# A change to a kernel

A Trainium2 kernel in Tile. Each change is traced through the code before it is run; then its result is given, and at the end why.

## The inputs

From the reference program:

~~~python
D_MODEL = 1024
BATCH = 1
SEQ = 256
DEPTH = 1
HEAD_DIM = 64
DIL_GROUPS = ((128, 1), (512, 4), (2048, 16))
A_HEADS_PER_GROUP = 4
A_HEADS = A_HEADS_PER_GROUP * len(DIL_GROUPS)
A_OUT = A_HEADS_PER_GROUP * HEAD_DIM
B_HEADS = 4
B_V_DIM = 2 * HEAD_DIM
B_OUT = B_HEADS * B_V_DIM
C_HEADS = 4
C_OUT = C_HEADS * HEAD_DIM
IDX_HEADS = 8
IDX_DIM = 64
TOPK_MAX = 256
D_FF = 2816
NUM_BUCKETS = 32
MAX_DISTANCE = 2048
BIAS_HEADS = A_HEADS + B_HEADS + C_HEADS
Q_BLOCK = 128
RMS_EPS = 1e-6
A_QKV_COLS = 3 * A_HEADS * HEAD_DIM
B_QK_COLS = 4 * B_HEADS * HEAD_DIM
B_V_COLS = B_HEADS * B_V_DIM
C_COLS = C_HEADS * HEAD_DIM + 2 * HEAD_DIM
IDX_COLS = IDX_HEADS * IDX_DIM + IDX_DIM + IDX_HEADS
GATE_COLS = 3 * D_MODEL
N_IN = A_QKV_COLS + B_QK_COLS + B_V_COLS + C_COLS + IDX_COLS + GATE_COLS
CTX_LEN = 256
GRID_W = 64
HY_WIDTH = 512
HY_BANDS = 16
HY_EMB = 2 * HY_BANDS + 1
HY_FILTER_ORDER = 64
HY_DECAY_TARGET = 1e-2
HY_DECAY_SHORT = 0.3
HY_DECAY_LONG = 1.5
def setup_inputs(seed=0):
    out = dict(first_inputs(seed))
    for name, value in second_inputs(seed + 1).items():
        if name != "x":
            out[name + "_2"] = value
    return out
def setup_inputs(seed=0):
    import zlib
    import numpy as np
    out = dict(_drawn_inputs(seed))
    spreads = {}
    factors = {'diff_lambda': 3.464,
     'hy_conv_b_2': 3.187,
     'hy_ffn_b1_2': 4.201,
     'hy_ffn_b2_2': 2.736,
     'hy_freq_2': 7.518,
     'rw_ln_b_2': 7.163}
    for name, (base, spread) in spreads.items():
        noise = np.random.default_rng([zlib.crc32(name.encode()), seed]).standard_normal(out[name].shape)
        drawn = base * np.exp(spread * noise) if base else spread * noise
        out[name] = jnp.asarray(drawn.astype(out[name].dtype))
    for name, factor in factors.items():
        out[name] = (out[name] * factor).astype(out[name].dtype)
    return out
~~~

## The kernel

This version passes the check below. Parts that the changes do not touch are left out, as marked.

~~~python
import math
from contextlib import ExitStack
import numpy as np
import concourse.bacc as bacc
import concourse.bass as bass
import concourse.tile as tile
from concourse import mybir
from concourse.bass_utils import run_bass_kernel_spmd as _run
F32 = mybir.dt.float32
F32R = mybir.dt.float32r
I32 = mybir.dt.int32
ALU = mybir.AluOpType
AF = mybir.ActivationFunctionType
AX = mybir.AxisListType
T = 256
D = 1024
KC = 8
DFF = 2816
# ... lines 19 to 23 left out
C_A, C_BQK, C_BV, C_C, C_IDX, C_GATE = 0, 2304, 3328, 3840, 4224, 4808
HYW = 512
RW0 = 1536
G2 = 3328
# ... lines 28 to 34 stand in the diff
               ("rk", 4), ("hyb", 4), ("n1pre", 8), ("qkg", 6), ("dnorm", 1), ("freq", 1), ("b1", 1),
               ("b2", 1)):
    PP_COLS[_n] = (_o, _o + _w)
    _o += _w
PP_W = _o
def _shape_constants():
    f32 = np.float32
    c = {}
    c["ident"] = np.eye(128, dtype=f32)
# ... lines 44 to 49 left out
    oh = np.zeros((32, 384), f32)
    for i in range(384):
        oh[bucket[max(dist[i], 0)], i] = 1.0
    c["onehot"] = oh
# ... lines 54 to 108 left out
    A = {}
# ... lines 110 to 112 left out
        A[name] = nc.dram_tensor(name, tuple(arr.shape), F32, kind="ExternalInput").ap()
# ... lines 114 to 141 left out
def _body(nc, tc, ctx, A, out):
    V, S, G, PE = nc.vector, nc.scalar, nc.gpsimd, nc.tensor
    PSUM = bass.MemoryType.PSUM
    keep = ctx.enter_context(tc.tile_pool(name="keep", bufs=1))
    small = ctx.enter_context(tc.tile_pool(name="small", bufs=4))
    dense = ctx.enter_context(ExitStack())
    hpool = dense.enter_context(tc.tile_pool(name="hpool", bufs=1))
    wraw = dense.enter_context(tc.tile_pool(name="wraw", bufs=4))
    wsp = dense.enter_context(tc.tile_pool(name="wsp", bufs=2))
    psM = ctx.enter_context(tc.tile_pool(name="psM", bufs=4, space=PSUM))
    psT = ctx.enter_context(tc.tile_pool(name="psT", bufs=2, space=PSUM))
    psX = ctx.enter_context(tc.tile_pool(name="psX", bufs=2, space=PSUM))
    dram = ctx.enter_context(tc.tile_pool(name="dram", bufs=1, space=bass.MemoryType.DRAM))
    def consts(name, shape, src=None, eng=None):
        t = keep.tile(list(shape), F32, name=name)
        (eng or S).dma_start(t, src if src is not None else A[name])
        return t
    xt = []
    for t in range(2):
        x_t = keep.tile([128, D], F32, name=f"x{t}")
        nc.sync.dma_start(x_t, A["x"][t * 128:(t + 1) * 128, :])
        xt.append(x_t)
    ident = consts("ident", [128, 128])
    pp = consts("pp", [128, PP_W])
    def P(name, i=0, n=1):
        a = PP_COLS[name][0]
        return pp[:, a + i:a + i + n]
    def bcast_row(pool, name, src, eng=None, **kw):
        n = src.shape[-1]
# ... lines 171 to 184 stand in the diff
            else:
                V.tensor_tensor(q, y, y, op=ALU.mult)
                V.tensor_tensor(q, q, h, op=ALU.mult)
            V.scalar_tensor_tensor(r if it == 2 else y, q, -1.5, y, op0=ALU.add, op1=ALU.mult)
        return r
    def mean_sq(x_ap, junk):
        ss = small.tile([128, 1], F32, name="ssq")
        n = x_ap.shape[-1]
        S.activation(junk, x_ap, AF.Square, scale=1.0 / math.sqrt(n), accum_out=ss)
        return ss
# ... lines 195 to 204 stand in the diff
    def wsplit(src, a, b):
        raw = wraw.tile([128, 1024], F32, name="wraw")
        rv = raw[:, :a * b].rearrange("p (a b) -> p a b", a=a)
        nc.sync.dma_start(rv, src.rearrange("(k p) n -> p k n", p=128))
        wh = wsp.tile([128, 1024], F32R, name="wh")[:, :a * b].rearrange("p (a b) -> p a b", a=a)
        wl = wsp.tile([128, 1024], F32R, name="wl")[:, :a * b].rearrange("p (a b) -> p a b", a=a)
        split(wh, wl, rv)
        return [(wh[:, j, :], wl[:, j, :]) for j in range(a)]
    def proj_tok(hT, w, kc, n0, n):
        hh, hl = hT
        ps = [psM.tile([128, 512], F32, name="mm")[:, :n] for _ in range(2)]
        for k0 in range(0, kc, 2):
            parts = wsplit(w[k0 * 128:(k0 + 2) * 128, n0:n0 + n], 2, n)
            for j, (wh, wl) in enumerate(parts):
                k = k0 + j
                for t in range(2):
                    sl = slice(t * 128, (t + 1) * 128)
                    PE.matmul(ps[t], hh[:, k, sl], wh, start=(k == 0), stop=False)
                    PE.matmul(ps[t], hh[:, k, sl], wl, start=False, stop=False)
                    PE.matmul(ps[t], hl[:, k, sl], wh, start=False, stop=(k == kc - 1))
        return ps
    def proj_feat_acc(o, parts, hT, k0, bank0):
        hh, hl = hT
        for j, (wh, wl) in enumerate(parts):
# ... lines 229 to 236 left out
    def proj_feat(hT, w, n0, n, take):
        mm = [psM.tile([128, 512], F32, name="mm") for _ in range((n + 255) // 256)]
# ... lines 239 to 248 left out
    def norm_T(xn, xs, gain_bc):
        hh, hl = new_hT()
        for t in range(2):
            rs = rsqrt(mean_sq(xs[t], xn[t]), 128, 1, 1e-6)
# ... lines 253 to 256 left out
    def ffn(xs, gain, wg, wu, wd, hooks):
        with ExitStack() as fx:
            tmp = fx.enter_context(tc.tile_pool(name="ffn_t", bufs=2))
            big = fx.enter_context(tc.tile_pool(name="ffn_b", bufs=1))
            gbc = bcast_row(tmp, "gbc", gain, bufs=1)
            nk = DFF // 128
            hid = big.tile([128, nk, T], F32, name="hid")
            hf = hid.rearrange("p a b -> p (a b)")
            hT = norm_T([hf[:, t * D:(t + 1) * D] for t in range(2)], xs, gbc)
            hooks.get(-1, lambda: None)()
            for n0 in range(0, DFF, 256):
                mm = [psM.tile([128, 512], F32, name="mm") for _ in range(2)]
# ... lines 269 to 274 left out
                S.activation(th, mm[0], AF.Tanh, scale=0.5)
                V.scalar_tensor_tensor(th, th, 1.0, mm[0], op0=ALU.add, op1=ALU.mult)
                V.tensor_tensor(hf[:, n0 * 2:n0 * 2 + 512], th, mm[1], op=ALU.mult)
                hooks.get(n0 // 256, lambda: None)()
            acc = [[psM.tile([128, 512], F32, name="mm") for _ in range(2)] for _ in range(2)]
            for k0 in range(0, nk, 2):
                fh = tmp.tile([128, 2, T], F32R, name="fh")
                fl = tmp.tile([128, 2, T], F32R, name="fl")
                split(fh, fl, hid[:, k0:k0 + 2, :])
                for j in range(2):
                    k = k0 + j
                    (wh, wl), = wsplit(wd[k * 128:(k + 1) * 128, :], 1, D)
                    for t in range(2):
                        sl = slice(t * 128, (t + 1) * 128)
                        for nh in range(2):
                            ns = slice(nh * 512, nh * 512 + 512)
                            PE.matmul(acc[t][nh], fh[:, j, sl], wh[:, ns], start=(k == 0), stop=False)
                            PE.matmul(acc[t][nh], fh[:, j, sl], wl[:, ns], start=False, stop=False)
                        for nh in range(2):
                            ns = slice(nh * 512, nh * 512 + 512)
                            PE.matmul(acc[t][nh], fl[:, j, sl], wh[:, ns], start=False, stop=(k == nk - 1))
            for t in range(2):
# ... lines 297 to 302 stand in the diff
            with tc.tile_pool(name="at_n", bufs=1) as nt:
# ... lines 304 to 325 stand in the diff
            dl = bcast_row(tmp, "dl", A["diff_lambda"].rearrange("a b -> (a b)"), bufs=1)
            dp = tmp.tile([128, 2, 64], F32, name="dp", bufs=1)
            dlv = dl.rearrange("p (a b c) -> p a b c", a=2, b=2)
            V.tensor_tensor(dp, dlv[:, :, 0, :], dlv[:, :, 1, :], op=ALU.mult)
# ... lines 330 to 335 left out
            gqk = tmp.tile([128, 3], F32, name="gqk", bufs=1)
            gv = P("qkg", 0, 6).rearrange("p (a b) -> p a b", b=2)
            V.scalar_tensor_tensor(gqk, gv[:, :, 0], 0.125, gv[:, :, 1], op0=ALU.mult, op1=ALU.mult)
            dump("hmixT", hT[0].bitcast(F32).rearrange("p a b -> p (a b)"))
# ... lines 340 to 348 stand in the diff
                return ap.unsqueeze(2).to_broadcast([ap.shape[0], ap.shape[1], n])
            def scaled(dst, ps, rs):
                V.tensor_tensor(v3(dst), v3(ps), bc(rs, 64), op=ALU.mult)
            tcount = [0]
            def evac_copy(dst, src):
                tcount[0] += 1
                if tcount[0] % 2:
# ... lines 356 to 395 stand in the diff
                S.activation(lg, lg, AF.Exp, bias=nm, accum_out=sm)
                ri = small.tile([128, 1], F32, name="ri")
                V.reciprocal(ri, sm)
# ... lines 399 to 410 stand in the diff
                nk = 128 * (t + 1)
                sl = slice(t * 128, (t + 1) * 128)
                acc = tmp.tile([128, 256], F32, name="isc")[:, :nk]
                for i in range(4):
                    hs = (i, i + 2) if i < 2 else (i + 2, i + 4)
                    r = slice((i % 2) * 64, (i % 2) * 64 + 64)
                    ps = psX.tile([128, 2, 256], F32, name="px")
                    for j, h in enumerate(hs):
                        PE.matmul(ps[:, j, :nk], qiT[r, h // 2, sl], kiT[r, :nk], start=True, stop=True)
                    rl = tmp.tile([128, 2, 256], F32, name="rl")
                    S.activation(rl[:, :, :nk], ps[:, :, :nk], AF.Relu, scale=0.125)
                    for j, h in enumerate(hs):
                        V.scalar_tensor_tensor(acc, rl[:, j, :nk], wi[:, t, h:h + 1],
                                               causal[:, 256 - nk:] if h == 0 else acc,
                                               op0=ALU.mult, op1=ALU.add)
                for r in range(8):
                    m8 = small.tile([128, 8], F32, name="m8")
                    V.max(m8, acc)
                    V.match_replace(acc, m8, acc, GONE)
                V.tensor_scalar(acc, acc, -2e38, NEG, op0=ALU.is_gt, op1=ALU.mult)
                for e in range(2):
                    ps = psX.tile([128, 2, 256], F32, name="px")
                    r = slice(e * 64, e * 64 + 64)
                    for pr in range(2):
                        PE.matmul(ps[:, pr, :nk], cqT[r, pr, sl], ckT[r, :nk], start=True, stop=True)
                    for pr in range(2):
                        h = 2 * pr + e
                        lg = tmp.tile([128, 768], F32, name="lgs")[:, :nk]
# ... lines 439 to 469 stand in the diff
                for h in range(4):
                    r = slice((h % 2) * 64, (h % 2) * 64 + 64)
                    ps = psX.tile([128, 2, 256], F32, name="px")
                    for m in range(2):
                        PE.matmul(ps[:, m, :nk], bqT[r, m * 2 + h // 2, sl], bkT[r, m * 2 + h // 2, :nk],
                                  start=True, stop=True)
                    ws = []
                    for m in range(2):
                        lg = tmp.tile([128, 768], F32, name="lgs")[:, :nk]
# ... lines 479 to 486 stand in the diff
                    V.scalar_tensor_tensor(l0, l1, r1, l0, op0=ALU.mult, op1=ALU.add)
                    po = psX.tile([128, 512], F32, name="px")[:, :128]
                    pv(l0, nk // 128, lambda j: bv[:, j, h * 128:h * 128 + 128], po)
# ... lines 490 to 550 stand in the diff
                for h in range(4):
                    lg = tmp.tile([128, 768], F32, name="lgs")[:, :3 * nk]
                    mx = small.tile([128, 3], F32, name="mx3")
                    for g in range(3):
                        hd = g * 4 + h
                        r = slice((hd % 2) * 64, (hd % 2) * 64 + 64)
                        ps = psX.tile([128, 512], F32, name="px")
                        PE.matmul(ps[:, :nk], aqT[r, hd // 2, sl], akT[r, hd // 2, :nk], start=True, stop=True)
                        V.tensor_tensor_reduce(lg[:, g * nk:(g + 1) * nk], ps[:, :nk], bias_of(t, hd, nk),
# ... lines 560 to 575 stand in the diff
                dump(f"oC{t}", oC[t])
            yT = new_hT()
            for t in range(2):
                sl = slice(t * 128, (t + 1) * 128)
                transposes(lambda j0, k, ps: split(yT[0][:, j0:j0 + k, sl], yT[1][:, j0:j0 + k, sl], ps), y[t], KC)
            for nh in range(2):
                ns = slice(nh * 512, nh * 512 + 512)
                po = proj_tok(yT, A["w_out"], KC, nh * 512, 512)
                for t in range(2):
                    V.scalar_tensor_tensor(xs[t][:, ns], po[t], 0.5, xs[t][:, ns], op0=ALU.mult, op1=ALU.add)
    mfm = keep.tile([128, 2, 2, KC], F32, name="mfm")
    mrows = dram.tile([12, 512], F32, name="mrows")
    def modulation(side, blocks):
        with ExitStack() as fx:
            tmp = fx.enter_context(tc.tile_pool(name="md_t", bufs=1, side=side))
# ... lines 591 to 593 left out
            S.activation(th, cr, AF.Tanh, scale=0.5)
            V.tensor_scalar(th, th, 0.5, 0.5, op0=ALU.mult, op1=ALU.add)
            V.tensor_tensor(cr, cr, th, op=ALU.mult)
            pt = psT.tile([128, 4, 128], F32, name="tr")
            PE.transpose(pt[:, 0, :16], cr, ident[:16, :16])
# ... lines 599 to 603 left out
            for b in blocks:
# ... lines 605 to 608 left out
                ps = psX.tile([128, 512], F32, name="px")
# ... lines 610 to 622 left out
                pt = psT.tile([128, 4, 128], F32, name="tr")
# ... lines 624 to 635 left out
    def norm_mod_T(tmp, xs, r, hT=None, tag="nm_u"):
        hh, hl = hT or new_hT()
        for t in range(2):
            xn = tmp.tile([128, D], F32, name="xn")
            rs = rsqrt(mean_sq(xs[t], xn), 128, 1, 1e-6)
            V.tensor_scalar(xn, xs[t], rs, None, op0=ALU.mult)
            sl = slice(t * 128, (t + 1) * 128)
            def put(j0, k, ps):
                u = tmp.tile([128, 4, 128], F32, name="nm_u", tag=tag)
                for j in range(k):
                    c = j0 + j
                    V.tensor_scalar(u[:, j, :], ps[:, j, :], mfm[:, r, 0, c:c + 1], mfm[:, r, 1, c:c + 1],
                                    op0=ALU.mult, op1=ALU.add)
                split(hh[:, j0:j0 + k, sl], hl[:, j0:j0 + k, sl], u)
# ... lines 650 to 676 left out
    def mix_take(c, z, j):
        def take(ci, ps):
            zz, jj = z(ci), j + ci
            V.tensor_scalar(zz, ps, c["mu01"][:, jj:jj + 1], None, op0=ALU.mult)
            V.scalar_tensor_tensor(zz[:, 1:T], ps[:, 0:T - 1], P("mu", jj), zz[:, 1:T], op0=ALU.mult, op1=ALU.add)
            V.scalar_tensor_tensor(zz[:, 0:T - 1], ps[:, 1:T], P("mu", 14 + jj), zz[:, 0:T - 1],
                                   op0=ALU.mult, op1=ALU.add)
        return take
    def rwkv(rp, c, zr, zk, zv, zl, S0):
# ... lines 686 to 695 left out
            ps = psT.tile([128, 4, 128], F32, name="tr")
# ... lines 697 to 705 left out
        ssp = psX.tile([128, 512], F32, name="px")
# ... lines 707 to 710 left out
        rs = rsqrt(ssp[:, 0:16], 128, 16, 1e-24, op=ALU.max)
        rst_ = psT.tile([128, 4, 128], F32, name="tr")
# ... lines 713 to 718 left out
        for p2 in range(2):
            ps = psX.tile([128, 2, T], F32, name="px")
# ... lines 721 to 729 left out
        AR, TB, W = {}, {}, {}
# ... lines 731 to 733 left out
        psY = [psM.tile([128, 512], F32, name="mm") for _ in range(2)] if emit else None
# ... lines 735 to 743 left out
                ps = psX.tile([128, 4, HT], F32, name="px")
# ... lines 745 to 750 left out
                ps = psX.tile([128, 4, HT], F32, name="px")
# ... lines 752 to 804 left out
                        ps = psX.tile([128, 512], F32, name="px")[:, :4 * w].rearrange("p (q w) -> p q w", w=w)
# ... lines 806 to 823 left out
                ps = psT.tile([128, 512], F32, name="tr")
# ... lines 825 to 835 left out
                    ps = psT.tile([128, 4, 128], F32, name="tr")
# ... lines 837 to 843 left out
        mx = rp.tile([128, 32, 32], F32, name="mx", tag="sq")
# ... lines 845 to 877 left out
        ps = psX.tile([128, 16, 32], F32, name="px")
# ... lines 879 to 887 left out
        ps = psX.tile([128, 16, 32], F32, name="px")
# ... lines 889 to 921 left out
                pu = psT.tile([128, 512], F32, name="tr")
# ... lines 923 to 932 left out
            pz = psT.tile([128, 512], F32, name="tr")
# ... lines 934 to 942 left out
                ps = psX.tile([128, 4, 128], F32, name="px")
# ... lines 944 to 962 left out
        G.tensor_tensor(kms, kms, zr, op=ALU.mult)
# ... lines 964 to 966 left out
    def context_states(side):
        with ExitStack() as fx:
            tmp = fx.enter_context(tc.tile_pool(name="cx_t", bufs=1, side=side))
            c = rw_consts(tmp)
            zk = tmp.tile([128, 4, T], F32, name="zk")
            zv = tmp.tile([128, 4, T], F32, name="zv")
            zl = tmp.tile([128, T], F32, name="zl")
            with tc.tile_pool(name="cx_p", bufs=1, side=side) as t2:
                cx = [t2.tile([128, D], F32, name=f"ctx{t}") for t in range(2)]
                for t in range(2):
                    S.dma_start(cx[t], A["ctx_2"][t * 128:(t + 1) * 128, :])
                hT = norm_mod_T(t2, cx, 1, [t2.tile([128, KC, T], F32R, name=nm) for nm in ("chh", "chl")])
                w = A["w_in_2"]
                proj_feat(hT, w, RW0 + 512, 512, mix_take(c, lambda i: zk[:, i, :], 4))
                proj_feat(hT, w, RW0 + 1024, 512, mix_take(c, lambda i: zv[:, i, :], 8))
                proj_feat(hT, w, RW0 + 1536, 128, mix_take(c, lambda i: zl, 12))
            rp = fx.enter_context(tc.tile_pool(name="cx", bufs=1, side=side))
            S_, _, _, _ = rwkv(rp, c, None, zk, zv, zl, None)
            for d in range(2):
                dump(f"Sctx{d}", S_[d].rearrange("p a b c -> p (a b c)"))
                S.dma_start(Sctx[d], S_[d].rearrange("p a b c -> p (a b c)"))
    def load_kc(pool, name, src, kc, eng=None):
# ... lines 989 to 1007 left out
                ps = psX.tile([128, 512], F32, name="px")
# ... lines 1009 to 1035 left out
                p0 = psX.tile([128, 512], F32, name="px")
                PE.matmul(p0, h2[:, sl], w3[:, 0:512], start=True, stop=True)
                p1 = psX.tile([128, 512], F32, name="px")
# ... lines 1039 to 1047 left out
            psn = psX.tile([128, 512], F32, name="px")
# ... lines 1049 to 1053 left out
                ps = psX.tile([128, 512], F32, name="px")
# ... lines 1055 to 1060 left out
            ps = psX.tile([128, 512], F32, name="px")
# ... lines 1062 to 1069 left out
            def take(ci, ps):
                z, j = u[i][:, ci, :], i * 4 + ci
                S.activation(z, ps, AF.Identity, scale=P("convw", 12 + j), bias=P("convb", j))
                V.scalar_tensor_tensor(z[:, 1:T], ps[:, 0:T - 1], P("convw", j), z[:, 1:T],
                                       op0=ALU.mult, op1=ALU.add)
                V.scalar_tensor_tensor(z[:, 0:T - 1], ps[:, 1:T], P("convw", 24 + j), z[:, 0:T - 1],
                                       op0=ALU.mult, op1=ALU.add)
# ... lines 1077 to 1080 left out
        G.tensor_tensor(z, u[2], u[1], op=ALU.mult)
        zt = tmp.tile([128, 2, HYW], F32, name="zt", tag="u1")
        for t in range(2):
            ps = psM.tile([128, 512], F32, name="mm")
# ... lines 1085 to 1090 left out
            zf = [psM.tile([128, 512], F32, name="mm") for _ in range(2)]
# ... lines 1092 to 1104 left out
        for p2 in range(2):
            ps = psM.tile([128, 2, T], F32, name="mm")
# ... lines 1107 to 1121 left out
        for nh in range(2):
# ... lines 1123 to 1125 left out
    def mixer2(xs, spec, dft, spx):
# ... lines 1127 to 1131 left out
        with ExitStack() as fx:
            with ExitStack() as f2:
# ... lines 1134 to 1150 left out
                rp = f2.enter_context(tc.tile_pool(name="rw", bufs=1))
# ... lines 1152 to 1180 left out
                bon = psX.tile([128, 512], F32, name="px")
# ... lines 1182 to 1190 left out
                    pg = psX.tile([128, 512], F32, name="px")
# ... lines 1192 to 1242 left out
    def moe(xs):
        with ExitStack() as fx:
# ... lines 1245 to 1250 left out
            with ExitStack() as f2:
# ... lines 1252 to 1269 left out
                for t in range(2):
                    sl = slice(t * 128, (t + 1) * 128)
                    rs = rsqrt(mean_sq(xs[t], h2[t]), 128, 1, 1e-6)
# ... lines 1273 to 1276 left out
                    ps = psX.tile([128, 512], F32, name="px")
                    for k in range(KC):
                        PE.matmul(ps[:, :NE], h2T[:, k, sl], rw[:, k, :], start=(k == 0), stop=(k == KC - 1))
                    mx = small.tile([128, 1], F32, name="mx")
# ... lines 1281 to 1286 left out
                    pt = psT.tile([128, 4, 128], F32, name="tr")
# ... lines 1288 to 1298 left out
                on = t1.tile([NE, T], F32, name="on")
# ... lines 1300 to 1303 left out
                pt = psT.tile([128, 4, 128], F32, name="tr")
# ... lines 1305 to 1313 left out
                    ps = psX.tile([128, 512], F32, name="px")
# ... lines 1315 to 1321 left out
                for t in range(2):
                    V.tensor_tensor(ph[:, t], ph[:, t], aff[:, t, :].unsqueeze(2).to_broadcast([128, NE, CAP]), op=ALU.mult)
                    for e0 in range(0, NE, 4):
                        pt = psT.tile([128, 4, 128], F32, name="tr")
# ... lines 1326 to 1331 left out
            acc = [[psM.tile([128, 512], F32, name="mm") for _ in range(2)] for _ in range(2)]
# ... lines 1333 to 1337 left out
            for e in range(NE):
# ... lines 1339 to 1341 left out
                    ps = psX.tile([128, 512], F32, name="px")
# ... lines 1343 to 1352 left out
                pt = psT.tile([128, 4, 128], F32, name="tr")
# ... lines 1354 to 1360 left out
                for nh in range(2):
                    ns = slice(nh * 512, nh * 512 + 512)
                    ps = psT.tile([128, 512], F32, name="tr")
                    for q in range(4):
                        for g in range(4):
                            PE.matmul(ps[32 * g:32 * g + 32, :], hid[:, q, 32 * g:32 * g + 32],
                                      w2t[q][g // 2][:, g % 2, ns], start=(q == 0), stop=(q == 3),
                                      skip_group_check=True)
                    S.activation(ye[:, nh, :], ps, AF.Copy)
# ... lines 1370 to 1373 left out
            for t in range(2):
                mo = tmp.tile([128, D], F32, name="mo", bufs=1)
                for nh in range(2):
                    S.activation(mo[:, nh * 512:nh * 512 + 512], acc[t][nh], AF.Copy)
                dump(f"moe{t}", mo)
                jk = tmp.tile([128, D], F32, name="jk", bufs=1)
                rs = rsqrt(mean_sq(mo, jk), 128, 1, 1e-6)
                V.scalar_tensor_tensor(mo, mo, rs, m5p, op0=ALU.mult, op1=ALU.mult)
# ... lines 1382 to 1388 stand in the diff
    attention(xt)
    mark("attn")
    for t in range(2):
        dump(f"x2{t}", xt[t])
    spx = ExitStack()
    spec = []
    def filter_and_modulation():
        sp = spx.enter_context(tc.tile_pool(name="sp", bufs=1, side="right"))
        spec.append(sp.tile([128, 2, 2, HYW], F32, name="spec"))
        spec.append(load_kc(sp, "dft", A["dft"], 2))
        hyena_filter(spec[0], spec[1], "right")
        modulation("right", (1, 2))
# ... lines 1401 to 1405 left out
    dense.close()
# ... lines 1407 to 1418 left out
~~~

## The check

Each version is built for the chip and then run in the instruction-level simulator with its race detector on. The run must end, and the outputs must be finite and agree with the reference within bounds. A version can fail by a data race, a semaphore race, a deadlock, NaN or inf, wrong values, a read of memory that it has not written, or a refusal by the build. The simulator fills memory that was never written with NaN and refuses most reads of bytes that still belong to an earlier tile. Tile gives a tile its slot at its first write; tiles of one tag take their slots in the order in which the code first writes them, while other ready work may be reordered; a deadlock over slots is found when the kernel is built. The race detector takes semaphore waits and drains, with what follows from them, as order. Queue order serves between TensorE's matmuls and transposes, except in the row-tile case below; on another engine it does not order a compute instruction's write after an earlier compute instruction's read, whatever the distance. It also counts as data races, when nothing orders them, two engines on one PSUM bank and 32-partition quadrant, reads included; two matmuls from different row tiles of one tiling mode into one bank and quadrant; and two Pool instructions in which different Q7 cores both read or both write the same 16 partitions, the cores being counted from each operand's start partition. A wait on an engine's compute instruction covers its earlier compute instructions. Most reads of SBUF or PSUM bytes last written under another tensor's name are refused, padding included.

## Change 1, to the kernel above

~~~diff
--- before.py
+++ after.py
@@ -28,7 +28,7 @@
 DEC = math.exp(-0.5)
 CH = 64
 NCH = T // CH
-HOOK1 = 3
+HOOK1 = 2
 PP_COLS = {}
 _o = 0
 for _n, _w in (("convw", 36), ("convb", 12), ("mu", 28), ("w0", 8), ("a0", 8), ("kk", 4), ("ka", 4),
@@ -171,14 +171,14 @@
         t = pool.tile([128, n], F32, name=name, **kw)
         (eng or S).dma_start(t, src.rearrange("(o n) -> o n", o=1).to_broadcast([128, n]))
         return t
-    def rsqrt(ss, p, n, eps, op=ALU.add):
-        h = small.tile([128, n], F32, name="rsz")[:p]
+    def rsqrt(ss, p, n, eps, op=ALU.add, pool=None):
+        h = (pool or small).tile([128, n], F32, name="rsz")[:p]
         V.tensor_scalar(h, ss, float(eps), 0.5, op0=op, op1=ALU.mult)
-        yi = small.tile([128, n], I32, name="rsi")[:p]
+        yi = (pool or small).tile([128, n], I32, name="rsi")[:p]
         V.tensor_scalar(yi, h.bitcast(I32), -0.5, 1597463007.0 - 2.0 ** 22 - 2.0 ** 31, op0=ALU.mult, op1=ALU.add)
         y = yi.bitcast(F32)
-        q = small.tile([128, n], F32, name="rsq")[:p]
-        r = small.tile([128, n], F32, name="rsr")[:p]
+        q = (pool or small).tile([128, n], F32, name="rsq")[:p]
+        r = (pool or small).tile([128, n], F32, name="rsr")[:p]
         for it in range(3):
             if n == 1:
                 V.tensor_scalar(q, y, y, h, op0=ALU.mult, op1=ALU.mult)
@@ -195,10 +195,10 @@
     def split(dst_h, dst_l, src):
         S.activation(dst_h, src, AF.Copy)
         V.tensor_tensor(dst_l, src, dst_h.bitcast(F32), op=ALU.subtract)
-    def transposes(dst_fn, src, n):
+    def transposes(dst_fn, src, n, dense=True):
         for j0 in range(0, n, 4):
             k = min(4, n - j0)
-            ps = psT.tile([128, 4, 128], F32, name="tr")
+            ps = psM.tile([128, 4, 128], F32, name="mm") if dense else psT.tile([128, 4, 128], F32, name="tr")
             for j in range(k):
                 PE.transpose(ps[:, j, :], src[:, (j0 + j) * 128:(j0 + j + 1) * 128], ident)
             dst_fn(j0, k, ps[:, :k, :])
@@ -297,6 +297,21 @@
                 for nh in range(2):
                     ns = slice(nh * 512, nh * 512 + 512)
                     V.scalar_tensor_tensor(xs[t][:, ns], acc[t][nh], 0.25, xs[t][:, ns], op0=ALU.mult, op1=ALU.add)
+    skew = dram.tile([20, 128, 384], F32, name="skew")
+    def bias_rows():
+        with tc.tile_pool(name="br", bufs=1, side="right") as tmp:
+            onehot = tmp.tile([32, 384], F32, name="onehot")
+            S.dma_start(onehot, A["onehot"])
+            bmask = tmp.tile([20, 384], F32, name="bmask")
+            S.dma_start(bmask, A["biasmask"])
+            table = tmp.tile([32, 20], F32, name="table")
+            S.dma_start(table, A["rel_bias"])
+            pb = psX.tile([128, 512], F32, name="px")
+            PE.matmul(pb[:20, :384], table, onehot, start=True, stop=True)
+            V.tensor_tensor(bmask, pb[:20, :384], bmask, op=ALU.add)
+            bd = dram.tile([20, 384], F32, name="bd")
+            G.dma_start(bd, bmask)
+            G.dma_start(skew, bd[:].unsqueeze(1).to_broadcast([20, 128, 384]))
     def attention(xs):
         with ExitStack() as fx:
             tmp = fx.enter_context(tc.tile_pool(name="at_t", bufs=2))
@@ -304,22 +319,10 @@
                 hT = norm_T([nt.tile([128, D], F32, name=f"xn{t}") for t in range(2)], xs,
                             bcast_row(nt, "gbc", A["mix_norm"]))
             big = fx.enter_context(tc.tile_pool(name="at_b", bufs=1))
+            small2 = fx.enter_context(tc.tile_pool(name="small2", bufs=2))
             w_in = A["w_in"]
-            onehot = tmp.tile([32, 384], F32, name="onehot", bufs=1)
-            S.dma_start(onehot, A["onehot"])
-            bmask = tmp.tile([20, 384], F32, name="bmask", bufs=1)
-            S.dma_start(bmask, A["biasmask"])
-            table = tmp.tile([32, 20], F32, name="table", bufs=1)
-            S.dma_start(table, A["rel_bias"])
             causal = tmp.tile([128, 256], F32, name="causal", bufs=1)
             S.dma_start(causal, A["causal"])
-            pb = psX.tile([128, 512], F32, name="px")
-            PE.matmul(pb[:20, :384], table, onehot, start=True, stop=True)
-            V.tensor_tensor(bmask, pb[:20, :384], bmask, op=ALU.add)
-            bd = dram.tile([20, 384], F32, name="bd")
-            G.dma_start(bd, bmask)
-            skew = dram.tile([20, 128, 384], F32, name="skew")
-            G.dma_start(skew, bd[:].unsqueeze(1).to_broadcast([20, 128, 384]))
             bias = big.tile([128, 20, 256], F32, name="bias")
             sk = skew[:]
             G.dma_start(bias, bass.AP(sk.tensor, sk.offset + 127, [[383, 128], [128 * 384, 20], [1, 256]]))
@@ -340,9 +343,9 @@
             def head_rs(ps, nh):
                 sq = tmp.tile([128, 512], F32, name="sq", bufs=1)
                 S.activation(sq[:, :nh * 64], ps, AF.Square, scale=0.125)
-                ss = small.tile([128, 8], F32, name="hss")[:, :nh]
+                ss = small2.tile([128, 8], F32, name="hss")[:, :nh]
                 V.tensor_reduce(ss, sq[:, :nh * 64].rearrange("p (h e) -> p h e", e=64), axis=AX.X, op=ALU.add)
-                return rsqrt(ss, 128, nh, 1e-6)
+                return rsqrt(ss, 128, nh, 1e-6, pool=small2)
             def v3(ap):
                 return ap.rearrange("p (h e) -> p h e", e=64)
             def bc(ap, n):
@@ -356,40 +359,74 @@
                     S.activation(dst, src, AF.Copy)
                 else:
                     V.tensor_copy(dst, src)
-            p1 = proj_tok(hT, w_in, KC, C_C, 512)
-            p2 = proj_tok(hT, w_in, KC, C_C + 512, 456)
+            oA = [big.tile([128, 256], F32, name=f"oA{t}") for t in range(2)]
+            oB = [big.tile([128, 512], F32, name=f"oB{t}") for t in range(2)]
+            oC = [big.tile([128, 256], F32, name=f"oC{t}") for t in range(2)]
+            def evac_later(jobs, last=None):
+                for n0, n, take in jobs:
+                    ps = proj_tok(hT, w_in, KC, n0, n)
+                    if last:
+                        last()
+                    last = lambda take=take, ps=ps: take(ps)
+                return last
             cqT = big.tile([128, 2, T], F32, name="cqT")
             ckT = big.tile([128, T], F32, name="ckT")
             cv = big.tile([128, 2, 64], F32, name="cv")
             qiT = big.tile([128, 4, T], F32, name="qiT")
             kiT = big.tile([128, T], F32, name="kiT")
             wi = big.tile([128, 2, 8], F32, name="wi")
-            for t in range(2):
-                sl = slice(t * 128, (t + 1) * 128)
-                rs = head_rs(p1[t][:, :320], 5)
-                qn = tmp.tile([128, 512], F32, name="qn")
-                scaled(qn[:, :256], p1[t][:, :256], rs[:, :4])
-                kn = tmp.tile([128, 2, 64], F32, name="kn", bufs=1)
-                V.tensor_scalar(kn[:, 0, :], p1[t][:, 256:320], rs[:, 4:5], None, op0=ALU.mult)
-                V.tensor_scalar(kn[:, 1, :], p1[t][:, 256:320], rs[:, 4:5], None, op0=ALU.mult)
-                S.activation(cv[:, t, :], p1[t][:, 320:384], AF.Copy)
-                qi = tmp.tile([128, 512], F32, name="qi", bufs=1)
-                S.activation(qi[:, 0:128], p1[t][:, 384:512], AF.Copy)
-                S.activation(qi[:, 128:512], p2[t][:, :384], AF.Copy)
-                ki = tmp.tile([128, 2, 64], F32, name="ki", bufs=1)
-                V.tensor_copy(ki[:, 0, :], p2[t][:, 384:448])
-                V.tensor_copy(ki[:, 1, :], p2[t][:, 384:448])
-                V.tensor_scalar(wi[:, t, :], p2[t][:, 448:456], 8 ** -0.5, None, op0=ALU.mult)
-                ps = psT.tile([128, 4, 128], F32, name="tr")
-                PE.transpose(ps[:, 0, :], qn[:, 0:128], ident)
-                PE.transpose(ps[:, 1, :], qn[:, 128:256], ident)
-                PE.transpose(ps[:, 2, :], kn.rearrange("p a b -> p (a b)"), ident)
-                PE.transpose(ps[:, 3, :], ki.rearrange("p a b -> p (a b)"), ident)
-                S.activation(cqT[:, :, sl], ps[:, 0:2, :], AF.Copy)
-                V.tensor_scalar(ckT[:, sl], ps[:, 2, :], gqk[:, 2:3], None, op0=ALU.mult)
-                V.tensor_copy(kiT[:, sl], ps[:, 3, :])
-                transposes(lambda j0, k, ps: S.activation(qiT[:, :, sl], ps, AF.Copy), qi, 4)
-            def softmax_pv(lg, nk, mx, vf, ps_o, os):
+            bqT = big.tile([128, 4, T], F32, name="bqT")
+            bkT = big.tile([128, 4, T], F32, name="bkT")
+            bv = big.tile([128, 2, 512], F32, name="bv")
+            aqT = big.tile([128, 6, T], F32, name="aqT")
+            akT = big.tile([128, 6, T], F32, name="akT")
+            av = big.tile([128, 2, 768], F32, name="av")
+            def take_c(p1, p2):
+                for t in range(2):
+                    sl = slice(t * 128, (t + 1) * 128)
+                    rs = head_rs(p1[t][:, :320], 5)
+                    qn = tmp.tile([128, 512], F32, name="qn")
+                    scaled(qn[:, :256], p1[t][:, :256], rs[:, :4])
+                    for j in range(2):
+                        V.tensor_scalar(qn[:, 256 + j * 64:320 + j * 64], p1[t][:, 256:320], rs[:, 4:5], None,
+                                        op0=ALU.mult)
+                        V.tensor_copy(qn[:, 384 + j * 64:448 + j * 64], p2[t][:, 384:448])
+                    S.activation(cv[:, t, :], p1[t][:, 320:384], AF.Copy)
+                    qi = tmp.tile([128, 512], F32, name="qi")
+                    S.activation(qi[:, 0:128], p1[t][:, 384:512], AF.Copy)
+                    S.activation(qi[:, 128:512], p2[t][:, :384], AF.Copy)
+                    V.tensor_scalar(wi[:, t, :], p2[t][:, 448:456], 8 ** -0.5, None, op0=ALU.mult)
+                    def put(j0, k, ps):
+                        S.activation(cqT[:, :, sl], ps[:, 0:2, :], AF.Copy)
+                        V.tensor_scalar(ckT[:, sl], ps[:, 2, :], gqk[:, 2:3], None, op0=ALU.mult)
+                        V.tensor_copy(kiT[:, sl], ps[:, 3, :])
+                    transposes(put, qn, 4)
+                    transposes(lambda j0, k, ps: S.activation(qiT[:, :, sl], ps, AF.Copy), qi, 4)
+            def take_qk(ps, put):
+                for t in range(2):
+                    rs = head_rs(ps[t], 8)
+                    qn = tmp.tile([128, 512], F32, name="qn")
+                    scaled(qn, ps[t], rs)
+                    transposes(lambda j0, k, pt: put(slice(t * 128, (t + 1) * 128), pt), qn, 4)
+            def put_bq(sl, pt):
+                S.activation(bqT[:, :, sl], pt, AF.Copy)
+            def put_bk(sl, pt):
+                V.tensor_scalar(bkT[:, :, sl], pt, gqk[:, 1:2], None, op0=ALU.mult)
+            def put_a(b):
+                def put(sl, pt):
+                    nq = max(0, min(4, 6 - b))
+                    if nq:
+                        S.activation(aqT[:, b:b + nq, sl], pt[:, :nq, :], AF.Copy)
+                    if nq < 4:
+                        V.tensor_scalar(akT[:, b + nq - 6:b - 2, sl], pt[:, nq:, :], gqk[:, 0:1], None, op0=ALU.mult)
+                return put
+            def take_v(dst, c0):
+                def take(ps):
+                    for t in range(2):
+                        n = ps[t].shape[-1]
+                        S.activation(dst[:, t, c0:c0 + n], ps[t], AF.Copy)
+                return take
+            def softmax(lg, mx):
                 nm = small.tile([128, 1], F32, name="nm")
                 V.tensor_scalar(nm, mx, -1.0, None, op0=ALU.mult)
                 sm = small.tile([128, 1], F32, name="sm")
@@ -399,12 +436,9 @@
                 return ri
             def pv(lg, nk, vf, ps_o):
                 pT = tmp.tile([128, 6, 128], F32, name="pT")
-                transposes(lambda j0, k, ps: evac_copy(pT[:, j0:j0 + k, :], ps), lg, nk)
+                transposes(lambda j0, k, ps: evac_copy(pT[:, j0:j0 + k, :], ps), lg, nk, dense=False)
                 for j in range(nk):
                     PE.matmul(ps_o, pT[:, j, :], vf(j), start=(j == 0), stop=(j == nk - 1))
-            oA = [big.tile([128, 256], F32, name=f"oA{t}") for t in range(2)]
-            oB = [big.tile([128, 512], F32, name=f"oB{t}") for t in range(2)]
-            oC = [big.tile([128, 256], F32, name=f"oC{t}") for t in range(2)]
             def bias_of(t, h, nk):
                 return bias[:, h, 0:256] if t else bias[:, h, 128:256]
             def attn_c(t):
@@ -439,31 +473,10 @@
                         V.tensor_tensor(lg, ps[:, pr, :nk], bias_of(t, 16 + h, nk), op=ALU.add)
                         mx = small.tile([128, 1], F32, name="mx")
                         V.tensor_tensor_reduce(lg, lg, acc, 1.0, GONE, ALU.add, ALU.max, accum_out=mx)
-                        ri = softmax_pv(lg, nk // 128, mx, None, None, None)
+                        ri = softmax(lg, mx)
                         po = psX.tile([128, 512], F32, name="px")[:, :64]
                         pv(lg, nk // 128, lambda j: cv[:, j, :], po)
                         V.tensor_scalar(oC[t][:, h * 64:h * 64 + 64], po, ri, None, op0=ALU.mult)
-            pq = proj_tok(hT, w_in, KC, C_BQK, 512)
-            pk = proj_tok(hT, w_in, KC, C_BQK + 512, 512)
-            bqT = big.tile([128, 4, T], F32, name="bqT")
-            bkT = big.tile([128, 4, T], F32, name="bkT")
-            bv = big.tile([128, 2, 512], F32, name="bv")
-            for t in range(2):
-                sl = slice(t * 128, (t + 1) * 128)
-                for pz, dst in ((pq, bqT), (pk, bkT)):
-                    rs = head_rs(pz[t], 8)
-                    qn = tmp.tile([128, 512], F32, name="qn")
-                    scaled(qn, pz[t], rs)
-                    if dst is bqT:
-                        transposes(lambda j0, k, ps: S.activation(dst[:, :, sl], ps, AF.Copy), qn, 4)
-                    else:
-                        transposes(lambda j0, k, ps: V.tensor_scalar(
-                            dst[:, :, sl], ps, gqk[:, 1:2], None, op0=ALU.mult), qn, 4)
-            pvv = proj_tok(hT, w_in, KC, C_BV, 512)
-            for t in range(2):
-                S.activation(bv[:, t, :], pvv[t], AF.Copy)
-            for t in range(2):
-                attn_c(t)
             def attn_b(t):
                 nk = 128 * (t + 1)
                 sl = slice(t * 128, (t + 1) * 128)
@@ -479,8 +492,7 @@
                         mx = small.tile([128, 1], F32, name="mx")
                         V.tensor_tensor_reduce(lg, ps[:, m, :nk], bias_of(t, 12 + h, nk), 1.0, GONE,
                                                ALU.add, ALU.max, accum_out=mx)
-                        ri = softmax_pv(lg, nk // 128, mx, None, None, None)
-                        ws.append((lg, ri))
+                        ws.append((lg, softmax(lg, mx)))
                     (l0, r0), (l1, r1) = ws
                     V.tensor_tensor(r1, r1, nlam, op=ALU.mult)
                     V.tensor_scalar(l0, l0, r0, None, op0=ALU.mult)
@@ -490,61 +502,6 @@
                     jk = tmp.tile([128, 128], F32, name="jk")
                     rs = rsqrt(mean_sq(po, jk), 128, 1, 1e-6)
                     V.tensor_scalar(oB[t][:, h * 128:h * 128 + 128], po, rs, 0.8, op0=ALU.mult, op1=ALU.mult)
-            aqT = big.tile([128, 6, T], F32, name="aqT")
-            akT = big.tile([128, 6, T], F32, name="akT")
-            av = big.tile([128, 2, 768], F32, name="av")
-            for c0 in range(0, 2304, 512):
-                n = min(512, 2304 - c0)
-                pa = proj_tok(hT, w_in, KC, c0, n)
-                for t in range(2):
-                    sl = slice(t * 128, (t + 1) * 128)
-                    if c0 < 1536:
-                        rs = head_rs(pa[t], 8)
-                        qn = tmp.tile([128, 512], F32, name="qn")
-                        scaled(qn, pa[t], rs)
-                        def put(j0, k, ps):
-                            b = c0 // 128
-                            nq = max(0, min(4, 6 - b))
-                            if nq:
-                                S.activation(aqT[:, b:b + nq, sl], ps[:, :nq, :], AF.Copy)
-                            if nq < 4:
-                                V.tensor_scalar(akT[:, b + nq - 6:b - 2, sl], ps[:, nq:, :], gqk[:, 0:1],
-                                                None, op0=ALU.mult)
-                        transposes(put, qn, 4)
-                    else:
-                        S.activation(av[:, t, c0 - 1536:c0 - 1536 + n], pa[t], AF.Copy)
-            for t in range(2):
-                attn_b(t)
-            y = [big.tile([128, D], F32, name=f"y{t}") for t in range(2)]
-            ydone = []
-            def branch(i, w, kc, src, tags, scale=None):
-                oh = big.tile([128, kc, T], F32R, name="oh", tag=tags[0])
-                ol = big.tile([128, kc, T], F32R, name="ol", tag=tags[1])
-                for t in range(2):
-                    sl = slice(t * 128, (t + 1) * 128)
-                    def put(j0, k, ps):
-                        if scale is not None:
-                            ob = tmp.tile([128, 4, 128], F32, name="qn")
-                            V.tensor_scalar(ob, ps, scale, None, op0=ALU.mult)
-                            ps = ob
-                        split(oh[:, :, sl], ol[:, :, sl], ps)
-                    transposes(put, src[t], kc)
-                for nh in range(2):
-                    ns = slice(nh * 512, nh * 512 + 512)
-                    pg = proj_tok(hT, w_in, KC, C_GATE + i * D + nh * 512, 512)
-                    gs = []
-                    for t in range(2):
-                        g_ = tmp.tile([128, 512], F32, name="gt")
-                        S.activation(g_, pg[t], AF.Tanh, scale=0.5)
-                        gs.append(g_)
-                    pb = proj_tok((oh, ol), A[w], kc, nh * 512, 512)
-                    for t in range(2):
-                        if not ydone:
-                            V.scalar_tensor_tensor(y[t][:, ns], gs[t], 1.0, pb[t], op0=ALU.add, op1=ALU.mult)
-                        else:
-                            V.scalar_tensor_tensor(gs[t], gs[t], 1.0, pb[t], op0=ALU.add, op1=ALU.mult)
-                            G.tensor_tensor(y[t][:, ns], y[t][:, ns], gs[t], op=ALU.add)
-                ydone.append(i)
             def attn_a(t):
                 nk = 128 * (t + 1)
                 sl = slice(t * 128, (t + 1) * 128)
@@ -560,16 +517,73 @@
                                                1.0, GONE, ALU.add, ALU.max, accum_out=mx[:, g:g + 1])
                     m1 = small.tile([128, 1], F32, name="mx")
                     V.tensor_reduce(m1, mx, axis=AX.X, op=ALU.max)
-                    ri = softmax_pv(lg, 3 * nk // 128, m1, None, None, None)
+                    ri = softmax(lg, m1)
                     po = psX.tile([128, 512], F32, name="px")[:, :64]
                     kt = nk // 128
                     pv(lg, 3 * kt, lambda j: av[:, j % kt, ((j // kt) * 4 + h) * 64:((j // kt) * 4 + h) * 64 + 64], po)
                     V.tensor_scalar(oA[t][:, h * 64:h * 64 + 64], po, ri, None, op0=ALU.mult)
-            branch(2, "w_branch_c", 2, oC, ("cqT", "oCl"))
+            y = [big.tile([128, D], F32, name=f"y{t}") for t in range(2)]
+            ydone = []
+            def gates(i, nh):
+                pg = proj_tok(hT, w_in, KC, C_GATE + i * D + nh * 512, 512)
+                gs = []
+                for t in range(2):
+                    g_ = tmp.tile([128, 512], F32, name="gt", bufs=4)
+                    S.activation(g_, pg[t], AF.Tanh, scale=0.5)
+                    gs.append(g_)
+                return gs
+            def branch_in(kc, src, tags, scale=None):
+                oh = big.tile([128, kc, T], F32R, name="oh", tag=tags[0])
+                ol = big.tile([128, kc, T], F32R, name="ol", tag=tags[1])
+                for t in range(2):
+                    sl = slice(t * 128, (t + 1) * 128)
+                    def put(j0, k, ps):
+                        if scale is not None:
+                            ob = tmp.tile([128, 4, 128], F32, name="qn")
+                            V.tensor_scalar(ob, ps, scale, None, op0=ALU.mult)
+                            ps = ob
+                        split(oh[:, :, sl], ol[:, :, sl], ps)
+                    transposes(put, src[t], kc)
+                return oh, ol
+            def branch(w, kc, oT, nh, gs):
+                ns = slice(nh * 512, nh * 512 + 512)
+                pb = proj_tok(oT, A[w], kc, nh * 512, 512)
+                for t in range(2):
+                    if nh not in ydone:
+                        V.scalar_tensor_tensor(y[t][:, ns], gs[t], 1.0, pb[t], op0=ALU.add, op1=ALU.mult)
+                    else:
+                        V.scalar_tensor_tensor(gs[t], gs[t], 1.0, pb[t], op0=ALU.add, op1=ALU.mult)
+                        G.tensor_tensor(y[t][:, ns], y[t][:, ns], gs[t], op=ALU.add)
+                ydone.append(nh)
+            p1 = proj_tok(hT, w_in, KC, C_C, 512)
+            p2 = proj_tok(hT, w_in, KC, C_C + 512, 456)
+            p0 = proj_tok(hT, w_in, KC, 0, 512)
+            take_c(p1, p2)
+            for t in range(2):
+                attn_c(t)
+            last = evac_later([(c0, 512, lambda ps, c0=c0: take_qk(ps, put_a(c0 // 128))) for c0 in (512, 1024)] +
+                              [(1536, 512, take_v(av, 0)), (2048, 256, take_v(av, 512))],
+                              lambda: take_qk(p0, put_a(0)))
+            p3 = proj_tok(hT, w_in, KC, C_BQK, 512)
+            last()
             for t in range(2):
                 attn_a(t)
-            branch(1, "w_branch_b", 4, oB, ("bqT", "bkT"), P("dnorm"))
-            branch(0, "w_branch_a", 2, oA, ("qiT", "oCl"))
+            last = evac_later([(C_BQK + 512, 512, lambda ps: take_qk(ps, put_bk)), (C_BV, 512, take_v(bv, 0))],
+                              lambda: take_qk(p3, put_bq))
+            last()
+            for t in range(2):
+                attn_b(t)
+            cT = branch_in(2, oC, ("cqT", "oCl"))
+            for nh in range(2):
+                branch("w_branch_c", 2, cT, nh, gates(2, nh))
+            gs = [gates(0, nh) for nh in range(2)]
+            aT = branch_in(2, oA, ("qiT", "oCl"))
+            for nh in range(2):
+                branch("w_branch_a", 2, aT, nh, gs[nh])
+            gs = [gates(1, nh) for nh in range(2)]
+            bT = branch_in(4, oB, ("bqT", "bkT"), P("dnorm"))
+            for nh in range(2):
+                branch("w_branch_b", 4, bT, nh, gs[nh])
             for t in range(2):
                 dump(f"oA{t}", oA[t])
                 dump(f"oB{t}", oB[t])
@@ -1382,7 +1396,7 @@
                 V.tensor_tensor(mo, mo, xs[t], op=ALU.add)
                 nc.sync.dma_start(out[t * 128:(t + 1) * 128, :], mo)
     ffn(xt, A["ffn1_norm"], A["ffn1_w_gate"], A["ffn1_w_up"], A["ffn1_w_down"],
-        {-1: lambda: modulation("right", (0,)), HOOK1: lambda: context_states("right")})
+        {-1: lambda: (modulation("right", (0,)), bias_rows()), HOOK1: lambda: context_states("right")})
     for t in range(2):
         dump(f"x1{t}", xt[t])
     mark("ffn1")
~~~

### Trace

**Step 1. Hunks in order.**
- `HOOK1` 3 → 2: `context_states` runs after another gate/up trip of ffn1.
- `rsqrt` gains `pool`: tags rsz, rsi, rsq, rsr may come from another pool.
- `transposes` gains `dense=True`: its PSUM tile moves from psT "tr" (2 slots) to psM "mm" (4 slots).
- `bias_rows` is new: onehot, bmask, table in a right-side pool "br"; one px bank; DRAM tiles bd and skew.
- `attention`: the bias block goes; pool small2 (2 bufs) arrives and `head_rs` uses it.
- Projection group C becomes `take_c`; kn and ki fold into qn; qi gets 2 bufs. `take_qk`, `put_a`, `take_v` and `evac_later` are new.
- `softmax_pv` → `softmax`; `pv` uses `dense=False`.
- `branch` is split into `gates`, `branch_in` and `branch`; gt has 4 bufs; the order becomes c, a, b.
- The -1 hook also calls `bias_rows`.

**Step 2. HOOK1.** Does `context_states` need anything made between trips 2 and 3? Its modulation rows come from hook -1, called before the loop. It writes Sctx, which is used later. `hooks.get(n0 // 256, ...)` hits 2 at n0 = 512, and ffn1 has 11 trips. The hook sits between trips whose mm tiles have all been read, so no bank is held over it.

**Step 3. bias_rows.** Who writes each byte first? onehot, bmask and table are DMA-loaded. The matmul has K=32, M=20, N=384, which is 1536 bytes in one bank. `V.tensor_tensor(bmask, pb[:20, :384], bmask, op=ALU.add)` has one PSUM input, which is legal. `G.dma_start(bd, bmask)` precedes the skew broadcast, and both operands are Tile-tracked DRAM tiles. skew is created in `_body` before attention and written in hook -1; `bias` reads it through `sk.tensor` with the same pattern as before. "br" opens after modulation's right-side pool has closed, so stack order holds. It takes about 3.2 KiB and closes before the context pools open. The lambda resolves `modulation` and `bias_rows` at call time, after both are defined.

**Step 4. First psM pressure: p1, p2, p0.** p1 and p2 fill 4 slots; p0 needs slots 5 and 6 before `take_c` is written. Is there a cycle? p0[0] waits for one release. The readers of p1[0] are `head_rs`, `scaled`, two tensor_scalars into qn, the cv copy and the qi copy. They need sq, small2, qn and qi, and no psM slot. p2[0] is read by the copies into qn and qi and by wi. So trip t=0 frees two slots, and p0[0] and p0[1] take them.

The t=0 transposes then need p1[1] or p2[1] released. The t=1 readers need the second qn and second qi, and both tags have 2 bufs (`qi = tmp.tile([128, 512], F32, name="qi")` dropped `bufs=1`). sq has one buffer, freed by its tensor_reduce. The small2 tags have two slots each. With kn and ki gone, no single-buffered tile waits on a transpose. These reads are ready work and may be scheduled ahead of the blocked transposes. With bufs=1 on qi this would have been a cycle; with 2 it closes. p0's wh/wl hold wsp slots, but no reader of p1 or p2 needs wsp.

After that, p0 keeps 2 slots and the transposes rotate through the other 2.

**Step 5. evac_later by hand.** Trip 1: `ps = proj_tok(512)` takes 2 slots beside p0, which makes 4. `last()` is `take_qk(p0, put_a(0))`: p0[0] is read by Square and `scaled`, then its slot serves the transpose of qn; t=1 is alike. Trip 2 (1024): two slots come from those finished transposes, then `take_qk` of 512 with b=4. Trip 3 (1536): `take_qk` of 1024, b=8. Trip 4 (2048, n=256): `take_v(av, 0)`. The return value is `take_v(av, 512)`, called after p3 is projected: 2+2 slots. p3 then stays through `attn_a`. Does `attn_a` need psM? It uses psX, and `pv` passes `dense=False`, so psT. The second evac_later evacuates p3 beside C_BQK+512, then bk beside C_BV, then bv by `last()`. Default arguments bind take, ps and c0, so no late-binding slip.

**Step 6. Indices.** put_a: b=0 gives nq=4, aqT[0:4]. b=4 gives nq=2, aqT[4:6] and akT[0:2] from pt[2:]. b=8 gives nq=0, akT[2:6]. av gets 0:512 and 512:768. In take_c, qn columns 256:384 hold k twice and 384:512 hold ki twice; `put` reads planes 0:2, 2 and 3 as before, all four written. p2 is read up to column 456 of 456.

**Step 7. Reads before writes.** `attn_c` follows `take_c`; `attn_a` follows all aqT, akT and av takes; `attn_b` follows bq, bk and bv. gqk and nlam are produced earlier. `softmax` uses only lg and mx; its printed body never used nk.

**Step 8. Branches.** Does ydone by nh work? Branch c: nh=0 is absent, so y is written, then 0 is appended; nh=1 likewise. Branches a and b both take the accumulate arm. Each y half is written once before any `G.tensor_tensor` reads it. gt: the four tiles of `gates(0, ·)` wait for branch c's four, whose readers precede them in code; branch b's wait on branch a's. No cycle. Tag "oCl": aT's lower half waits for branch c's matmuls, already in code. "cqT" and "qiT" were last read in `attn_c`, "bqT"/"bkT" in `attn_b`. In branch b kc=4, so `ob` is fully written.

**Step 9. Other transposes callers now on psM.** norm_T and norm_mod_T run with no other bank held in the printed places. In moe, `acc` holds all 4 mm slots; a `transposes` call inside the expert loop would stall. The printed lines there use psT.tile directly; lines 1339-1341, 1343-1352, 1354-1360 and 1370-1373 are left out. Transposes use all 128 rows with one writer per bank, and the mm readers wait by Tile's tracking.

**Step 10. Space.** at_t changes by +2 KiB qi, +4 KiB gt, and about -4 KiB for onehot, bmask, table, kn and ki; small2 adds about 1 KiB. The visible attention pools come to roughly 175 KiB against about 208 KiB; the exact total cannot be formed.

**Step 11. Weighing.** No fault was found. The riskiest place is p0's first write with p1 and p2 holding all four mm slots, closed by `qi = tmp.tile([128, 512], F32, name="qi")` and qn with two buffers each. The remaining doubt is a hidden `transposes` call under moe's four accumulators. The forecast is a pass, with a slot deadlock as the next likeliest outcome.

Verdict before the run: it passes the check (chance of passing: 83 in 100).

### Result

The version passed the check.

## Why change 1 passed

A near version deadlocked:

~~~text
DeadlockException: Deadlock detected!
Tile qi_4081 (needed by I-4082, InstActivation from kernel.py::397) is waiting for a slot of tag 'qi' (without tag= or offset=, a tile's tag is its name) of pool 'at_t' (bufs=1); all of that tag's slots are held by qi_4037.
Tile mm_3937 (needed by I-3945, InstMatmult from kernel.py::222) is waiting for a slot of tag 'mm' (without tag= or offset=, a tile's tag is its name) of pool 'psM' (bufs=4); all of that tag's slots are held by mm_3716, mm_3790, mm_3863, mm_3864.
[cut]
~~~

From that version to this one:

~~~diff
--- before.py
+++ after.py
@@ -363,6 +363,5 @@
             oB = [big.tile([128, 512], F32, name=f"oB{t}") for t in range(2)]
             oC = [big.tile([128, 256], F32, name=f"oC{t}") for t in range(2)]
-            def evac_later(jobs):
-                last = None
+            def evac_later(jobs, last=None):
                 for n0, n, take in jobs:
                     ps = proj_tok(hT, w_in, KC, n0, n)
@@ -394,5 +393,5 @@
                         V.tensor_copy(qn[:, 384 + j * 64:448 + j * 64], p2[t][:, 384:448])
                     S.activation(cv[:, t, :], p1[t][:, 320:384], AF.Copy)
-                    qi = tmp.tile([128, 512], F32, name="qi", bufs=1)
+                    qi = tmp.tile([128, 512], F32, name="qi")
                     S.activation(qi[:, 0:128], p1[t][:, 384:512], AF.Copy)
                     S.activation(qi[:, 128:512], p2[t][:, :384], AF.Copy)
@@ -559,18 +558,17 @@
             p1 = proj_tok(hT, w_in, KC, C_C, 512)
             p2 = proj_tok(hT, w_in, KC, C_C + 512, 456)
-            def first(ps):
-                take_c(p1, p2)
-                for t in range(2):
-                    attn_c(t)
-                take_qk(ps, put_a(0))
-            last = evac_later([(0, 512, first)] +
-                              [(c0, 512, lambda ps, c0=c0: take_qk(ps, put_a(c0 // 128))) for c0 in (512, 1024)] +
-                              [(1536, 512, take_v(av, 0)), (2048, 256, take_v(av, 512))])
+            p0 = proj_tok(hT, w_in, KC, 0, 512)
+            take_c(p1, p2)
+            for t in range(2):
+                attn_c(t)
+            last = evac_later([(c0, 512, lambda ps, c0=c0: take_qk(ps, put_a(c0 // 128))) for c0 in (512, 1024)] +
+                              [(1536, 512, take_v(av, 0)), (2048, 256, take_v(av, 512))],
+                              lambda: take_qk(p0, put_a(0)))
             p3 = proj_tok(hT, w_in, KC, C_BQK, 512)
             last()
             for t in range(2):
                 attn_a(t)
-            last = evac_later([(C_BQK + 512, 512, lambda ps: (take_qk(p3, put_bq), take_qk(ps, put_bk))),
-                               (C_BV, 512, take_v(bv, 0))])
+            last = evac_later([(C_BQK + 512, 512, lambda ps: take_qk(ps, put_bk)), (C_BV, 512, take_v(bv, 0))],
+                              lambda: take_qk(p3, put_bq))
             last()
             for t in range(2):
~~~

The order could most easily have broken at the first projections. p1 and p2 fill psM's four slots, p0 takes the two that the t=0 readers free, and `take_c`'s dense transposes need "mm" slots too. Tile's rule, given in the check, decides: slots of one tag go in code order.

In the near version `evac_later` ran `first` only after the projection that starts at column 512. That projection's tile therefore stood ahead of `take_c`'s transposes. The message shows it: mm_3937 waits while mm_3716 and mm_3790 (likely `p1[1]` and `p2[1]`) and mm_3863 and mm_3864 (likely p0) hold every slot. qi_4081, the t=1 copy, waits for qi_4037. That tile is freed only by its transposes, which queue behind mm_3937. `p1[1]` is in turn released only by the copy into qi.

Two edits cut this. `qi = tmp.tile([128, 512], F32, name="qi")` has the pool's two buffers, so the t=1 readers finish without any transpose. `take_c(p1, p2)` now stands directly after p0, so its transposes get the two freed slots while p0 keeps the other two. Likewise `lambda: take_qk(p0, put_a(0))` and `lambda: take_qk(p3, put_bq)`, passed as `last`, leave at most two projections, four tiles, waiting. Either edit alone was not run; by the code each alone still leaves a cycle.

On a chip. No chip run of this version is shown, and a pass in the simulator leaves that open.

The trace in hindsight. Step 4 decided it. It found that the t=1 readers need a second qi buffer, and that one buffer "would have been a cycle", which matches the near version's message in kind. Step 5 correctly held the waiting projections to two at a time, the other half of the cure, though the last step names only the qi and qn buffers.

Step 3's "about 3.2 KiB" is false: 1536 + 1536 + 80 bytes make about 3.1 KiB, with no effect on the verdict. Step 10's "small2 adds about 1 KiB" is false too: its five tags (hss, rsz, rsi, rsq, rsr) hold 32 bytes per partition each in two buffers, 320 bytes in all, again with no effect on the verdict. 

Step 9 rested on left-out moe lines, and step 10 on a total it could not form. The pass settles both for the build: no slot cycle and enough space.

To carry over. When transposes move into the PSUM pool that also holds deferred projections, list that tag's first writes in code order and check that the readers freeing the oldest tiles need no slot of a tag whose slots are all held by tiles whose release waits on a later slot of that PSUM tag.
